# A change to a kernel

A Trainium2 kernel in raw Bass. Each change is traced through the code before it is run; then its result is given, and at the end why.

## The inputs

From the reference program:

~~~python
D_MODEL = 1024
BATCH = 1
SEQ = 256
DEPTH = 2
GRID_W = 64
HEAD_DIM = 64
ATTN_HEADS = 8
ATTN_KV_HEADS = 2
ATTN_WIDTH = ATTN_HEADS * HEAD_DIM
KV_WIDTH = ATTN_KV_HEADS * HEAD_DIM
HY_HEADS = 4
HY_WIDTH = HY_HEADS * HEAD_DIM
HY_ORDER = 2
FN_GROUPS = 4
FN_WIDTH = FN_GROUPS * HEAD_DIM
D_MIX = ATTN_WIDTH + HY_WIDTH + FN_WIDTH
HY_PROJ = (HY_ORDER + 1) * HY_WIDTH
IN_COLS = ATTN_WIDTH + 2 * KV_WIDTH + HY_PROJ + FN_WIDTH
Q_BLOCK = 128
ROPE_THETA = 10000.0
SHORT_CONV = 3
HY_BANDS = 8
HY_POS_FEATS = 1 + 2 * HY_BANDS
HY_FILTER_WIDTH = 64
HY_FILTERS = HY_ORDER * 2 * HY_WIDTH
HY_FAST_DECAY_PCT = 0.3
HY_SLOW_DECAY_PCT = 1.5
HY_DECAY_TARGET = 1e-2
PEER_KEYS = 128
PEER_EXPERTS = PEER_KEYS * PEER_KEYS
PEER_HEADS = 8
PEER_DK = 256
PEER_TOPK = 16
PEER_TOKEN_BLOCK = 128
EPS = 1e-6
kernel_name = 'hybrid_attn_hyena_fnet_peer_encoder'
_drawn_inputs = setup_inputs
def setup_inputs(seed: int = 0) -> dict:
    key = jax.random.key(seed)
    ks = jax.random.split(key, 32)
    def nrm(k, shape, scale):
        return jax.random.normal(k, shape, jnp.float32) * scale
    def gain(k, shape):
        return 1.0 + 0.02 * jax.random.normal(k, shape, jnp.float32)
    return {
        'x': nrm(ks[0], (BATCH, SEQ, D_MODEL), 1.0),
        'norm1_g': gain(ks[1], (DEPTH, D_MODEL)),
        'w_in': nrm(ks[2], (DEPTH, D_MODEL, IN_COLS), D_MODEL ** -0.5),
        'q_norm_g': gain(ks[3], (DEPTH, HEAD_DIM)),
        'k_norm_g': gain(ks[4], (DEPTH, HEAD_DIM)),
        'hy_conv_w': nrm(ks[5], (DEPTH, SHORT_CONV, HY_PROJ), SHORT_CONV ** -0.5),
        'hy_conv_b': nrm(ks[6], (DEPTH, HY_PROJ), 0.02),
        'hy_w1': nrm(ks[7], (DEPTH, HY_POS_FEATS, HY_FILTER_WIDTH), HY_POS_FEATS ** -0.5),
        'hy_b1': nrm(ks[8], (DEPTH, HY_FILTER_WIDTH), 0.02),
        'hy_freq1': gain(ks[9], (DEPTH, HY_FILTER_WIDTH)),
        'hy_w2': nrm(ks[10], (DEPTH, HY_FILTER_WIDTH, HY_FILTER_WIDTH), HY_FILTER_WIDTH ** -0.5),
        'hy_b2': nrm(ks[11], (DEPTH, HY_FILTER_WIDTH), 0.02),
        'hy_freq2': gain(ks[12], (DEPTH, HY_FILTER_WIDTH)),
        'hy_w3': nrm(ks[13], (DEPTH, HY_FILTER_WIDTH, HY_FILTERS), HY_FILTER_WIDTH ** -0.5),
        'hy_bias': nrm(ks[14], (DEPTH, HY_ORDER, HY_WIDTH), 0.1),
        'fn_w': nrm(ks[15], (DEPTH, FN_GROUPS, HEAD_DIM, HEAD_DIM), HEAD_DIM ** -0.5),
        'fn_b': nrm(ks[16], (DEPTH, FN_WIDTH), 0.02),
        'mix_norm_g': gain(ks[17], (DEPTH, D_MIX)),
        'w_out': nrm(ks[18], (DEPTH, D_MIX, D_MODEL), D_MIX ** -0.5),
        'norm2_g': gain(ks[19], (DEPTH, D_MODEL)),
        'peer_w_query': nrm(ks[20], (DEPTH, D_MODEL, PEER_HEADS * PEER_DK), D_MODEL ** -0.5),
        'peer_sub_keys': nrm(ks[21], (DEPTH, 2, PEER_HEADS, PEER_KEYS, PEER_DK // 2), (PEER_DK // 2) ** -0.5),
        'peer_u': nrm(ks[22], (DEPTH, PEER_EXPERTS, D_MODEL), D_MODEL ** -0.5),
        'peer_v': nrm(ks[23], (DEPTH, PEER_EXPERTS, D_MODEL), PEER_HEADS ** -0.5),
        'final_g': gain(ks[24], (D_MODEL,)),
    }
def setup_inputs(seed=0):
    import zlib
    import numpy as np
    out = dict(_drawn_inputs(seed))
    spreads = {}
    factors = {'hy_freq2': 2.676, 'final_g': 2.815}
    for name, (base, spread) in spreads.items():
        noise = np.random.default_rng([zlib.crc32(name.encode()), seed]).standard_normal(out[name].shape)
        drawn = base * np.exp(spread * noise) if base else spread * noise
        out[name] = __import__('jax').numpy.asarray(drawn.astype(out[name].dtype))
    for name, factor in factors.items():
        out[name] = (out[name] * factor).astype(out[name].dtype)
    return out
~~~

## The kernel

This version passes the check below. Parts that the changes do not touch are left out, as marked.

~~~python
from contextlib import ExitStack
import concourse.bass as bass
from concourse import mybir
ALU = mybir.AluOpType
ACT = mybir.ActivationFunctionType
AX = mybir.AxisListType
F32 = mybir.dt.float32
F32R = mybir.dt.float32r
U32 = mybir.dt.uint32
P = 128
DEPTH = 2
SEQ = 256
D = 1024
TB = SEQ // P
DT = D // P
HEAD = 64
HEADS, KV_HEADS = 8, 2
# ... lines 18 to 24 left out
EPS = 1e-6
# ... lines 26 to 49 left out
XN = 19712
# ... lines 51 to 58 left out
B0, A0, O0, Q0, U0, V0, TILES = 0, 8, 16, 24, 40, 168, 296
# ... lines 60 to 66 left out
FNET_BANKS, ATTN_BANKS, HYENA_BANKS = ((4, 5), (6, 7)), ((1, 2), (3, 0)), ((4, 5), (6, 7))
# ... lines 68 to 73 left out
        self.sem, self.per_layer = sem, per_layer
def at(signal, layer, count):
    return signal.sem, layer * signal.per_layer + count
def hybrid_encoder(nc, x_in, w_proj, sub_keys, tab_u, tab_v, pvec, pmat, gain_qk, kconst, cfilter,
                   cdft, final_g, out):
    with ExitStack() as ctx:
        def sb(name, shape, dt=F32):
            return ctx.enter_context(nc.sbuf_tensor(name, shape, dt))
        def sig(name, per_layer):
            return Signal(ctx.enter_context(nc.semaphore(name)), per_layer)
# ... lines 84 to 96 left out
        small = sb("small", [P, 192])
        dist_abs = sb("dist_abs", [P, 4, P])
        sums = sb("sums", [P, 2, 2, SEQ])
        ps = ctx.enter_context(nc.psum_tensor("ps", [P, 8, 512], F32))
        x_hi, x_lo = x_hl[:, :, 0, :], x_hl[:, :, 1, :]
# ... lines 102 to 111 left out
        sin_r = kc[:, KC["sin"]:KC["sin"] + TB * HEAD].rearrange("p (b d) -> p b d", b=TB)
        neg_half = kc[:, KC["neg_half"]:KC["neg_half"] + 1]
        iota16 = kc[:, KC["iota16"]:KC["iota16"] + TOPK]
        def par(name, i=0, rows=P):
# ... lines 116 to 121 stand in the diff
        ms6 = small[:, 76:82]
        r6 = small[:, 82:88]
        ssg = small[:, 88:104]
        ms = small[:, 104:106]
        ms20 = small[:, 106:126]
        f_ms = small[:, 48:52]
        f_r = small[:, 52:56]
        f_n = small[:, 56:60]
# ... lines 130 to 150 left out
        xn = area(XN, 2048).rearrange("p (b d) -> p b d", b=TB)
# ... lines 152 to 202 left out
        half_used = sig("half_used", 2 * TILES)
# ... lines 204 to 215 left out
        f_root_done = sig("f_root_done", 1)
        f_scaled = sig("f_scaled", 1)
        spec_ready = sig("spec_ready", 4)
# ... lines 219 to 229 stand in the diff
        fn_m_done = sig("fn_m_done", 1)
        chan_done = sig("chan_done", 4)
        qkv_done = sig("qkv_done", TB)
        qk_sq = sig("qk_sq", 4)
# ... lines 234 to 268 left out
        out_first = sig("out_first", 1)
        out_added = sig("out_added", 12)
# ... lines 271 to 316 left out
        def _(sp):
# ... lines 318 to 417 left out
            sp.wait_ge(*at(whi_done, DEPTH - 1, (8192 + D) // SEQ))
            sp.wait_ge(*at(wlo_done, DEPTH - 1, (8192 + D) // SEQ))
            sp.dma_start(area(8192, D), final_g[:, :]).then_inc(fg_in.sem, 16)
            for b in range(TB):
                for h in range(2):
                    col = slice(h * 512, (h + 1) * 512)
                    sp.wait_ge(fin.sem, 2 * b + h + 1)
                    sp.dma_start(out[b * P:(b + 1) * P, col], xn[:, b, col]).then_inc(out_written.sem, 16)
# ... lines 426 to 434 left out
        def _(pe):
            mm, tr = nc.tensor.matmul, nc.tensor.transpose
            pe.wait_ge(const_in.sem, 16)
            for l in range(DEPTH):
# ... lines 439 to 441 left out
                def keep_clock(n, bank):
                    for _ in range(n):
                        mm(ps[:, bank, 0:P], ident, ident, start=True, stop=True)
# ... lines 445 to 448 left out
                def filter_layer_2(m, bank):
                    pe.wait_ge(*at(sine_done, m, 1))
                    mm(ps[:, bank, 0:256], fm[0:64, PM["w2"]:PM["w2"] + P], f_h1[0:64, :],
                       start=True, stop=True).then_inc(mlp_ready.sem, 1)
                def filter_taps(m, banks):
                    pe.wait_ge(*at(params_in, m, 16 * PARAM_PIECES))
                    pe.wait_ge(*at(sine_done, m, 2))
                    for n in range(2):
                        for b in range(TB):
                            rows = slice(64 * b, 64 * (b + 1))
                            last = mm(ps[:, banks[b] + n, :], f_h2[rows, b * P:(b + 1) * P],
# ... lines 460 to 462 left out
                def filter_norm(m, bank):
                    pe.wait_ge(*at(filt_total, m, 1))
                    for n in range(4):
                        last = mm(ps[:, bank, n:n + 1], f_total[:, n * P:(n + 1) * P], ones[:, 0:1], start=True, stop=True)
                    last.then_inc(f_norm_ready.sem, 1)
                def filter_spectrum(n, bank):
                    m, src = ((hcos, f_sum), (hsin, f_dif))[n // 2]
                    mm(ps[:, bank, :], m[:, n % 2, :], src[:, n % 2, :, :], start=True, stop=True)\
                        .then_inc(spec_ready.sem, 1)
                def fnet_matrix(m, bank):
                    pe.wait_ge(*at(params_in, m, 16 * PARAM_PIECES))
                    for n, name in enumerate(("bc", "bs")):
# ... lines 475 to 488 stand in the diff
                        for c in range(4 * h, 4 * h + 4):
                            bank = ps[:, c // 2, (c % 2) * 256:(c % 2) * 256 + 256]
                            col = slice((c % 4) * P, (c % 4 + 1) * P)
                            hi, lo = half(tab_hi, A0 + k, h)[:, col], half(tab_lo, A0 + k, h)[:, col]
                            mm(bank, hi, x_lo[:, k, :], start=(k == 0 and c % 2 == 0), stop=False,
                               skip_group_check=True)
                            mm(bank, hi, x_hi[:, k, :], start=False, stop=False, skip_group_check=True)
                            last = mm(bank, lo, x_hi[:, k, :], start=False, stop=(k == DT - 1), skip_group_check=True)
                        last.then_inc(half_used.sem, 1)
                def qkv(k):
                    pe.wait_ge(*at(h_hi, l, k + 1))
                    pe.wait_ge(*at(h_lo, l, k + 1))
                    for h in range(2):
                        in_halves(B0 + k, h)
                        hi, lo = half(tab_hi, B0 + k, h, 384), half(tab_lo, B0 + k, h, 384)
                        for b in range(TB):
                            tok = slice(b * P, (b + 1) * P)
                            bank = ps[:, 4 + 2 * b + h, 0:384]
                            mm(bank, x_hi[:, k, tok], lo, start=(k == 0), stop=False)
                            mm(bank, x_hi[:, k, tok], hi, start=False, stop=False)
                            last = mm(bank, x_lo[:, k, tok], hi, start=False, stop=(k == DT - 1))
                        last.then_inc(half_used.sem, 1)
                if l == 0:
# ... lines 512 to 523 left out
                    pe.wait_ge(*at(h_lo, l, DT))
# ... lines 525 to 550 left out
                pe.wait_ge(*at(h_lo, l, DT))
# ... lines 552 to 655 left out
                def output_tile(n, banks, before=None):
                    c, first, final = OUT_ORDER[n], n in (0, 2), n in (1, 5)
                    for h, b in ((h, b) for h in range(2) for b in range(TB)):
                        if b == 0:
                            in_halves(O0 + n, h)
                        hi, lo = half(tab_hi, O0 + n, h), half(tab_lo, O0 + n, h)
# ... lines 662 to 668 left out
                        if b == 1:
                            last.then_inc(half_used.sem, 1)
                def output_last():
                    for b in range(TB):
                        tok = slice(b * P, (b + 1) * P)
                        for n in (6, 7):
                            c = OUT_ORDER[n]
                            for h in range(2):
                                if b == 0:
                                    in_halves(O0 + n, h)
                                if n == 6 and HYENA_BANKS[b][h] == HYENA_SUMS:
                                    pe.wait_ge(*at(mean_sq, l, 4))
                                hi, lo = half(tab_hi, O0 + n, h), half(tab_lo, O0 + n, h)
# ... lines 682 to 685 left out
                                if b == 1:
                                    last.then_inc(half_used.sem, 1)
                        if b == 0:
                            last.then_inc(out_first.sem, 1)
# ... lines 690 to 715 left out
                output_tile(0, FNET_BANKS, {FNET_SUMS: ((mean_sq, 2),)})
# ... lines 717 to 724 left out
                output_tile(2, ATTN_BANKS, {ATTN_SUMS: ((mean_sq, 3),), 0: ((hyena_done, 2),)})
                for n in range(3, 6):
                    output_tile(n, ATTN_BANKS)
                pe.wait_ge(*at(out_added, l, 4))
                pe.wait_ge(*at(hyena_sq, l, 1))
                group_sums(4, 6, HYENA_SUMS)
# ... lines 731 to 742 stand in the diff
                            tile = part * 8 + h * 4 + c
# ... lines 744 to 753 stand in the diff
                for part, b in ((0, 0), (0, 1), (1, 0), (1, 1)):
                    if (part, b) == (0, 1):
                        pe.wait_ge(*at(query_dve, l, 2))
                    if (part, b) == (1, 0):
                        pe.wait_ge(*at(query_dve, l, 4))
                    for c in range(8 * part, 8 * part + 8):
                        last = mm(ps[:, 4 * b + c // 4, (c % 4) * P:(c % 4 + 1) * P],
# ... lines 761 to 764 left out
                def u_tile(i, s, signal, offset):
                    j = i * 4 + s
                    bank = ps[:, s // 2, (s % 2) * 256:(s % 2) * 256 + 256]
                    for h in range(2):
                        pe.wait_ge(*at(signal, l, j * 2 + offset + h + 1))
                        for k in range(4):
                            col = slice(k * P, (k + 1) * P)
                            hi, lo = half(tab_hi, s, h)[:, col], half(tab_lo, s, h)[:, col]
                            mm(bank, hi, x_lo[:, 4 * h + k, :], start=(h + k == 0), stop=False)
                            mm(bank, hi, x_hi[:, 4 * h + k, :], start=False, stop=False)
                            last = mm(bank, lo, x_hi[:, 4 * h + k, :], start=False, stop=(h + k == 4))
                        last.then_inc(half_used.sem, 1)
                def u_tile_joint(i, s, signal, offset):
                    j = i * 4 + s
                    for h in range(2):
                        pe.wait_ge(*at(signal, l, j * 2 + offset + h + 1))
                        for k in range(4):
                            col = slice(k * P, (k + 1) * P)
                            hi, lo = half(tab_hi, s, h)[:, col], half(tab_lo, s, h)[:, col]
                            mm(ps[:, s, :], hi, x_hl[:, 4 * h + k, :, :].rearrange("p a t -> p (a t)"),
                               start=(h + k == 0), stop=False, skip_group_check=True)
                            last = mm(ps[:, s, 0:256], lo, x_hi[:, 4 * h + k, :], start=False, stop=(h + k == 4),
                                      skip_group_check=True)
                        last.then_inc(half_used.sem, 1)
# ... lines 789 to 833 left out
                def v_product(i, first, final):
                    for s in range(4):
# ... lines 836 to 841 left out
                        for h, b in order:
                            if b == 0:
                                pe.wait_ge(*at(lo_dve, l, j * 2 + LO_V + h + 1))
                            hi, lo = half(tab_hi, s, h), half(tab_lo, s, h)
                            tok = slice(b * P, (b + 1) * P)
                            bank = ps[:, 4 + 2 * b + h, :]
                            mm(bank, w_hi[:, s % 2, tok], lo, start=(first and s == 0), stop=False,
                               skip_group_check=True)
                            mm(bank, w_hi[:, s % 2, tok], hi, start=False, stop=False, skip_group_check=True)
                            last = mm(bank, w_lo[:, s % 2, tok], hi, start=False, stop=last_tile,
                                      skip_group_check=True)
                            if b == 1:
                                last.then_inc(half_used.sem, 1)
# ... lines 855 to 879 left out
        def _(act):
            fn = nc.scalar.activation
            act.wait_ge(table_kept.sem, 1)
            fn(small[:, 125:126], small[:, 124:125], ACT.Square)
            for l in range(DEPTH):
                def upper(n, h, width=512):
                    if n >= 2:
                        act.wait_ge(*at(half_used, l, 2 * n - 2 if n in (A0, A0 + 1) else 2 * n + h - 3))
                    if h == 0:
                        act.wait_ge(*at(raw_in[n % 4], l, 16 * (n // 4 + 1)))
                    fn(half(tab_hi, n, h, width), half(raw, n, h, width), ACT.Copy).then_inc(hi_done.sem, 1)
                def square_sums():
                    for b in range(TB):
# ... lines 893 to 903 stand in the diff
                    act.wait_ge(*at(spec_ready, l, n + 1))
                    fn(spec_part[:, n, :], ps[:, bank, :], ACT.Copy).then_inc(part_done.sem, 1)
                def first_upper(h):
                    act.wait_ge(*at(half_used, l, h - 3))
# ... lines 908 to 922 left out
                def sine(m, n):
                    act.wait_ge(*at(sine_arg, m, n + 1))
                    rows = slice(0, (64, P)[n])
                    fn((f_h1, f_h2)[n][rows, :], arg[rows, :], ACT.Sin).then_inc(sine_done.sem, 1)
                def filter_squares(m, b):
                    act.wait_ge(*at(filt_done, m, b + 1))
                    fn(filt_sq[:, b, :, :, :], filt[:, b, :, :, :], ACT.Square).then_inc(filt_sq_done.sem, 1)
# ... lines 930 to 944 left out
                act.wait_ge(*at(half_used, l, 2 * (B0 + DT)))
                for h, b in ((1, 0), (1, 1), (0, 0), (0, 1)):
# ... lines 947 to 949 left out
                    fn(rope[:, start:start + cols], ps[:, 4 + 2 * b + h, 0:cols], ACT.Square).then_inc(qk_sq.sem, 1)
# ... lines 951 to 954 left out
                fn(ms20, ss20, ACT.Sqrt, bias=HEAD * EPS).then_inc(qk_sqrt.sem, 1)
# ... lines 956 to 960 left out
                for b in range(TB):
                    for g in range(KV_HEADS):
                        start = b * 640 + A_W + g * HEAD
                        last = fn(k_twice[:, b, g, :, :], rope[:, start:start + HEAD].rearrange("p (a d) -> p a d", a=1)
                                  .broadcast_to([P, 2, HEAD]), ACT.Copy,
                                  scale=r20[:, 10 * b + HEADS + g:10 * b + HEADS + g + 1])
# ... lines 967 to 969 left out
                for g, dst in ((3, k_t), (0, q_t[:, 0:2, :]), (1, q_t[:, 2:4, :])):
                    act.wait_ge(*at(qkT_ready, l, (2, 3, 0, 1)[g]))
                    fn(dst, ps[:, 4 + g, :].rearrange("p (k t) -> p k t", k=2), ACT.Copy,
                       scale=1.0 if g == 3 else float(HEAD) ** 0.5).then_inc(qkT_done.sem, 1)
                upper(13, 0)
                upper(13, 1)
                def exponentials(u):
                    act.wait_ge(*at(max_done, l, u + 1))
                    for s in range(4):
                        head = 10 * (u // 2) + 2 * s + u % 2
                        last = fn(probs[u][:, s, :],
                                  ps[:, UNIT_BANKS[u] + s // 2, (s % 2) * 256:(s % 2) * 256 + 256], ACT.Exp,
                                  bias=nmx[:, 4 * u + s:4 * u + s + 1], scale=r20[:, head:head + 1],
                                  accum_out=rs[:, 4 * u + s:4 * u + s + 1])
# ... lines 984 to 991 left out
                act.wait_ge(*at(half_used, l, 2 * (A0 + DT)))
                def channels_taken(g):
                    if g == 3:
                        fn(fn_u, ps[:, 3, :].rearrange("p (k t) -> p k t", k=2), ACT.Copy).then_inc(chan_done.sem, 1)
                    else:
                        fn(p_t[:, 2 * g:2 * g + 2, 1:257], ps[:, g, :].rearrange("p (k t) -> p k t", k=2),
                           ACT.Copy).then_inc(chan_done.sem, 1)
                def z_transposed(o):
                    act.wait_ge(*at(zT_ready, l, o + 1))
                    fn(z_t, ps[:, 0, :].rearrange("p (b c) -> p b c", b=TB), ACT.Copy).then_inc(zT_done.sem, 1)
# ... lines 1002 to 1008 left out
                def probs_transposed(u):
                    act.wait_ge(*at(pT_ready, l, u + 1))
                    fn(probs_t[:, u, 0, :, :], ps[:, UNIT_BANKS[u], :].rearrange("p (s q) -> p s q", q=P),
                       ACT.Copy).then_inc(pT_act.sem, 1)
                def attention_out(b):
                    act.wait_ge(*at(attn_ready, l, 2 * b + 2))
                    fn(mixed_sq[:, 0:4, b * P:(b + 1) * P], ps[:, 3, :].rearrange("p (k q) -> p k q", k=4),
                       ACT.Square).then_inc(attn_sq.sem, 1)
                    for k in range(4):
                        last = fn(x_hi[:, k, b * P:(b + 1) * P], ps[:, 3, k * P:(k + 1) * P], ACT.Copy,
                                  scale=par("gm", k))
# ... lines 1020 to 1029 left out
                for b in range(TB):
                    act.wait_ge(*at(fn1_ready, l, b + 1))
                    fn(fn_p[:, b, :, :, :], ps[:, 3 - b, :].rearrange("p (q m c) -> p q m c", q=2, m=2),
                       ACT.Copy).then_inc(fn1_done.sem, 1)
# ... lines 1034 to 1041 left out
                for q in range(2):
                    last = fn(fn_u[:, q, :], ps[:, 4, q * 256:(q + 1) * 256], ACT.Identity, bias=par("fb", q))
                last.then_inc(fn2_done.sem, 1)
                act.wait_ge(*at(fn2_done, l, 1))
                for q in range(2):
                    last = fn(x_hi[:, 6 + q, :], fn_u[:, q, :], ACT.Copy, scale=par("gm", 6 + q))
                last.then_inc(mix_hi.sem, 1)
                fn(mixed_sq[:, 6:8, :], fn_u, ACT.Square).then_inc(fnet_sq.sem, 1)
# ... lines 1050 to 1055 left out
                fn(mixed_sq[:, 4:6, :], conv[:, 0:2, :], ACT.Square).then_inc(hyena_sq.sem, 1)
                for q in range(2):
                    last = fn(x_hi[:, 4 + q, :], conv[:, q, :], ACT.Copy, scale=par("gm", 4 + q))
                last.then_inc(mix_hi.sem, 1)
                output_upper(4)
                for n in range(5, 8):
                    output_upper(n)
# ... lines 1063 to 1075 stand in the diff
                for g in range(4):
                    fn(query_t[:, 2 * g:2 * g + 2, :], ps[:, g, :].rearrange("p (k t) -> p k t", k=2),
                       ACT.Copy).then_inc(query_act.sem, 1)
                for n in range(Q0 + 10, U0 + 1):
# ... lines 1080 to 1083 left out
                for g in range(4):
                    act.wait_ge(*at(scores_ready, l, (3, 4, 7, 8)[g]))
                    fn(scores[:, 1, 4 * g:4 * g + 4, :], ps[:, 4 + g, :].rearrange("p (k n) -> p k n", k=4),
                       ACT.Copy).then_inc(scores_act.sem, 1)
                def u_upper(i, s):
                    for h in range(2):
                        act.wait_ge(*at(half_used, l, i * 8 + 2 * (U0 + s) + h - 3))
                        if h == 0:
                            act.wait_ge(*at(raw_in[s], l, i * 16 + 16 * (U0 // 4 + 1)))
                        fn(half(tab_hi, s, h), half(raw, s, h), ACT.Copy).then_inc(hi_done.sem, 1)
                def gelu(n, bank):
                    act.wait_ge(*at(half_used, l, n * 4 + 2 * U0 + 4))
                    fn(work[:, bass.ds(2 * n, 2), :], ps[:, bank, :].rearrange("p (k t) -> p k t", k=2),
# ... lines 1097 to 1115 left out
                def gelu_in_place(n, bank):
                    act.wait_ge(*at(summed, l, n - GATE0 // 2 + 1))
                    fn(ps[:, 2 * bank:2 * bank + 2, 0:256], sums[:, bank, :, :], ACT.Gelu).then_inc(gelu_done.sem, 1)
# ... lines 1119 to 1126 left out
                def one_hot_j(i, s, first):
# ... lines 1128 to 1130 left out
                    fn(onehot[:, 0, 1, :, :], dist_abs[:, :, :], ACT.Relu, scale=-1.0, bias=1.0).then_inc(hot_j_act.sem, 1)
# ... lines 1132 to 1163 left out
                def weight_upper(i, s):
                    fn(w_hi[:, s % 2, :], work[:, i * 4 + s, :], ACT.Copy).then_inc(whi_done.sem, 1)
                def v_quad(i, first=False):
                    for s in range(4):
                        for h in range(2):
                            act.wait_ge(*at(half_used, l, i * 8 + 2 * (V0 + s) + h - 3))
# ... lines 1170 to 1173 left out
                            fn(half(tab_hi, s, h), half(raw, s, h), ACT.Copy).then_inc(hi_done.sem, 1)
# ... lines 1175 to 1194 left out
            for n in range(2 * TB):
                act.wait_ge(last_added.sem, n + 1)
                fn(x_lo[:, 2 * n:2 * n + 2, :], x[:, n // 2, (n % 2) * 512:(n % 2 + 1) * 512]
                   .rearrange("p (k t) -> p k t", k=2), ACT.Square, scale=D ** -0.5,
                   accum_out=ss20[:, n:n + 1]).then_inc(last_sq.sem, 1)
        @block.gpsimd
        def _(pool):
            tt = nc.gpsimd.tensor_tensor
            pool.wait_ge(const_in.sem, 16)
            for l in range(DEPTH):
                def inverse_root(n, dst, src, width):
                    pool.wait_ge(*at(mean_sq, l, n))
                    tt(dst, src, neg_half.broadcast_to([P, width]), ALU.pow).then_inc(inv_root.sem, 1)
                def lower(n, h, width=512):
                    if n >= 2:
                        pool.wait_ge(*at(half_used, l, 2 * n - 2 if n in (A0, A0 + 1) else 2 * n + h - 3))
# ... lines 1211 to 1218 left out
                if l:
                    pool.wait_ge(*at(xn_done, l, TB))
# ... lines 1221 to 1243 left out
                for n in range(A0, A0 + DT):
# ... lines 1245 to 1248 left out
                for n in range(O0, O0 + 2):
# ... lines 1250 to 1252 left out
                for n in range(O0 + 2, Q0):
                    if n == O0 + 4:
# ... lines 1255 to 1258 left out
                for b in range(TB):
                    inverse_root(5 + b, rinv[:, b:b + 1], ms[:, b:b + 1], 1)
                def u_lower(i):
                    for s in range(4):
                        for h in range(2):
                            pool.wait_ge(*at(half_used, l, i * 8 + 2 * (U0 + s) + h - 3))
                            pool.wait_ge(*at(hi_done, l, i * 8 + 2 * (U0 + s) + h + 1))
                            tt(half(tab_lo, s, h), half(raw, s, h), half(tab_hi, s, h).bitcast(F32),
                               ALU.subtract).then_inc(lo_pool.sem, 1)
# ... lines 1268 to 1274 stand in the diff
                pool.wait_ge(*at(topk_done, l, 1))
                set_ones(CAND, P * SEQ).then_inc(unit_set.sem, 1)
                nc.gpsimd.memset(area(GATE0 * SEQ, UNIT_A - GATE0 * SEQ), 1.0).then_inc(unit_set.sem, 1)
# ... lines 1278 to 1288 left out
            for b in range(TB):
                pool.wait_ge(last_mean.sem, b + 1)
                tt(rinv[:, b:b + 1], ms[:, b:b + 1], neg_half, ALU.pow).then_inc(last_root.sem, 1)
        @block.vector
        def _(dve):
            v = nc.vector
            v.memset(small[:, 124:125], 0.0).then_inc(table_kept.sem, 1)
            for b in range(TB):
                dve.wait_ge(x_landed[b].sem, 16)
                v.memset(small[:, 126 + b:127 + b], 0.0).then_inc(layer_done.sem, 1)
            dve.wait_ge(const_in.sem, 16)
            count = [0]
            for l in range(DEPTH):
# ... lines 1302 to 1305 left out
                def norm_scale():
                    dve.wait_ge(*at(sq_sum, l, 2))
                    v.tensor_scalar(ms, ss, 1.0 / D, EPS, ALU.mult, ALU.add).then_inc(mean_sq.sem, 1)
                    dve.wait_ge(*at(inv_root, l, 1))
                    for b in range(TB):
                        v.tensor_scalar(xn[:, b, :], x[:, b, :], rinv[:, b:b + 1], None, ALU.mult)\
# ... lines 1312 to 1320 stand in the diff
                    rows = (64, P)[n]
                    dve.wait_ge(*at(mlp_ready, m, n + 1))
                    v.tensor_scalar(arg[0:rows, :], ps[0:rows, bank, 0:256], par(("b1", "b2")[n], rows=rows),
                                    par(("f1", "f2")[n], rows=rows), ALU.add, ALU.mult).then_inc(mlp_taken.sem, 1)
                    dve.wait_ge(*at(mlp_taken, m, n + 1))
                def sine_turns(n):
                    rows = (64, P)[n]
                    link(v.tensor_scalar(turns[0:rows, :], arg[0:rows, :], INV_2PI, ROUND, ALU.mult, ALU.add))
                    link(v.tensor_scalar(turns[0:rows, :], turns[0:rows, :], ROUND, None, ALU.subtract))
                def sine_argument(n):
                    rows = (64, P)[n]
                    for part in TWO_PI:
                        link(v.scalar_tensor_tensor(arg[0:rows, :], turns[0:rows, :], -part, arg[0:rows, :],
                                                    ALU.mult, ALU.add))
                    v.tensor_scalar(arg[0:rows, :], arg[0:rows, :], SIN_MAX, -SIN_MAX, ALU.min, ALU.max)\
                        .then_inc(sine_arg.sem, 1)
                def filter_decay(m, b, bank):
                    dve.wait_ge(*at(taps_ready, m, b + 1))
                    v.tensor_tensor(filt[:, b, :, :, :].rearrange("p o e c -> p (o e) c"),
                                    ps[:, bank:bank + 2, :].rearrange("p k (e c) -> p (k e) c", c=256),
                                    decay[:, b:b + 1, :].broadcast_to([P, 4, 256]), ALU.mult)\
# ... lines 1342 to 1348 left out
                def filter_total(m):
                    dve.wait_ge(*at(filt_sq_done, m, TB))
                    link(v.tensor_tensor(filt_sq[:, 0, :, :, :], filt_sq[:, 0, :, :, :], filt_sq[:, 1, :, :, :], ALU.add))
                    v.tensor_tensor(f_total.rearrange("p (o c) -> p o c", o=2), filt_sq[:, 0, :, 0, :],
                                    filt_sq[:, 0, :, 1, :], ALU.add).then_inc(filt_total.sem, 1)
                def filter_mean(m, bank):
                    dve.wait_ge(*at(f_norm_ready, m, 1))
                    v.tensor_scalar(f_ms, ps[:, bank, 0:4], EPS, None, ALU.add).then_inc(f_mean.sem, 1)
                def filter_scale(m):
# ... lines 1358 to 1362 left out
                    v.tensor_tensor(hb, hb, f_n, ALU.mult).then_inc(f_scaled.sem, 1)
# ... lines 1364 to 1459 left out
                def softmax_scale(u):
# ... lines 1461 to 1463 left out
                    v.tensor_tensor(probs[u], probs[u],
                                    rrs[:, 4 * u:4 * u + 4].rearrange("p (s a) -> p s a", a=1)
                                    .broadcast_to([P, 4, 256]), ALU.mult).then_inc(probs_done.sem, 1)
# ... lines 1467 to 1471 left out
                def mixed_lower(n, parts):
                    dve.wait_ge(*at(mix_hi, l, n))
                    for k, tok, src in parts:
                        last = v.scalar_tensor_tensor(x_lo[:, k, tok], src, par("gm", k),
                                                      x_hi[:, k, tok].bitcast(F32), ALU.mult, ALU.subtract)
# ... lines 1477 to 1479 left out
                def lower(n, h):
                    dve.wait_ge(*at(half_used, l, 2 * n + h - 3))
                    dve.wait_ge(*at(hi_done, l, 2 * n + h + 1))
                    v.tensor_tensor(half(tab_lo, n, h), half(raw, n, h), half(tab_hi, n, h).bitcast(F32),
                                    ALU.subtract).then_inc(lo_dve.sem, 1)
                def group_mean(n, g, width, bank):
# ... lines 1486 to 1497 stand in the diff
                            v.scalar_tensor_tensor(x[:, b, h * 512:(h + 1) * 512], ps[:, banks[b][h], :],
                                                   r6[:, 2 * g + b:2 * g + b + 1], x[:, b, h * 512:(h + 1) * 512],
                                                   ALU.mult, ALU.add).then_inc(out_added.sem, 1)
                rope3 = rope.rearrange("p (b n) -> p b n", b=TB)
                def sines(n, parts):
                    for bank, b, first, heads in parts:
# ... lines 1504 to 1508 left out
                        for e in range(2):
                            last = v.tensor_tensor(dst[:, :, :, e, :], src[:, :, :, 1 - e, :], sin[:, :, :, e, :], ALU.mult)
                    last.then_inc(sines_done.sem, 1)
                    dve.wait_ge(*at(sines_done, l, n))
                def turned(parts):
                    for bank, b, first, heads in parts:
                        qk = ps[:, bank, 0:heads * HEAD]
                        last = v.tensor_tensor(qk, qk, cos_g[:, b, first * HEAD:(first + heads) * HEAD], ALU.mult)
                    link(last)
                    for bank, b, first, heads in parts:
                        start = b * 640 + first * HEAD
                        last = v.tensor_tensor(rope[:, start:start + heads * HEAD], ps[:, bank, 0:heads * HEAD],
                                               rot[:, start:start + heads * HEAD], ALU.add)
# ... lines 1522 to 1525 left out
                dve.wait_ge(*at(half_used, l, 2 * (B0 + DT)))
# ... lines 1527 to 1532 left out
                for b in range(TB):
                    v.tensor_reduce(ss20[:, 10 * b:10 * b + 10], rope3[:, b, :].rearrange("p (n d) -> p n d", d=HEAD),
                                    AX.X, ALU.add).then_inc(qk_mean.sem, 1)
# ... lines 1536 to 1565 left out
                group_mean(2, 0, A_W, ATTN_SUMS)
                add_group(0, 2, FNET_BANKS)
                hyena_gate(1)
# ... lines 1569 to 1591 stand in the diff
                dve.wait_ge(*at(half_used, l, 2 * U0))
                for g in range(4):
                    v.tensor_copy(query_t[:, 8 + 2 * g:10 + 2 * g, :],
                                  ps[:, 4 + g, :].rearrange("p (k t) -> p k t", k=2)).then_inc(query_dve.sem, 1)
# ... lines 1596 to 1647 left out
                def u_lower_half(i, s, h):
                    dve.wait_ge(*at(half_used, l, i * 8 + 2 * (U0 + s) + h - 3))
# ... lines 1650 to 1684 left out
                def sum_pair(n, bank):
                    dve.wait_ge(*at(half_used, l, n * 4 + 2 * U0 + 4))
                    v.tensor_reduce(sums[:, bank, :, :],
                                    ps[:, 2 * bank:2 * bank + 2, :].rearrange("p k (a t) -> p k t a", a=2),
                                    AX.X, ALU.add).then_inc(summed.sem, 1)
                def gate_pair(n, bank, groups):
# ... lines 1691 to 1693 left out
                    v.tensor_tensor(pair, ps[:, 2 * bank:2 * bank + 2, 0:256], pair, ALU.mult).then_inc(gated.sem, 1)
# ... lines 1695 to 1734 left out
                def v_lower(i, s, h):
                    dve.wait_ge(*at(half_used, l, i * 8 + 2 * (V0 + s) + h - 3))
# ... lines 1737 to 1798 left out
                if l + 1 < DEPTH:
                    dve.wait_ge(*at(first_block, l, 2))
                    for b in range(TB):
                        if b == 1:
                            dve.wait_ge(*at(half_used, l, 2 * TILES))
                        v.tensor_tensor(x[:, b, :], ps[:, 4 + 2 * b:6 + 2 * b, :].rearrange("p k n -> p (k n)"),
                                        x[:, b, :], ALU.add).then_inc(layer_done.sem, 1)
                    dve.wait_ge(*at(layer_done, l, 2 * TB))
            for b in range(TB):
                for h in range(2):
                    col = slice(h * 512, (h + 1) * 512)
                    dve.wait_ge(*(at(half_used, DEPTH - 1, 2 * TILES - 1 + h) if b else at(first_block, DEPTH - 1, h + 1)))
                    v.tensor_tensor(x[:, b, col], ps[:, 4 + 2 * b + h, :], x[:, b, col], ALU.add)\
                        .then_inc(last_added.sem, 1)
            def last_average(b):
                dve.wait_ge(last_sq.sem, 2 * b + 2)
                v.scalar_tensor_tensor(ms[:, b:b + 1], ss20[:, 2 * b:2 * b + 1], EPS, ss20[:, 2 * b + 1:2 * b + 2],
                                       ALU.add, ALU.add).then_inc(last_mean.sem, 1)
# ... lines 1817 to 1928 left out
~~~

## The check

Each version is built for the chip and then run in the instruction-level simulator with its race detector on. The run must end, and the outputs must be finite and agree with the reference within bounds. A version can fail by a data race, a semaphore race, a deadlock, NaN or inf, wrong values, a read of memory that it has not written, or a refusal by the build. The simulator fills memory that was never written with NaN and refuses most reads of bytes that still belong to an earlier tile. The race detector takes semaphore waits and drains, with what follows from them, as order. Queue order serves between TensorE's matmuls and transposes, except in the row-tile case below; on another engine it does not order a compute instruction's write after an earlier compute instruction's read, whatever the distance. It also counts as data races, when nothing orders them, two engines on one PSUM bank and 32-partition quadrant, reads included; two matmuls from different row tiles of one tiling mode into one bank and quadrant; and two Pool instructions in which different Q7 cores both read or both write the same 16 partitions, the cores being counted from each operand's start partition. A wait on an engine's compute instruction covers its earlier compute instructions. Most reads of SBUF or PSUM bytes last written under another tensor's name are refused, padding included.

## Change 1, to the kernel above

~~~diff
--- before.py
+++ after.py
@@ -116,6 +116,7 @@
             return pv[0:rows, PV[name] + i:PV[name] + i + 1]
         ss = small[:, 0:2]
         rinv = small[:, 2:4]
+        ss4 = small[:, 60:64]
         ss20 = small[:, 4:24]
         r20 = small[:, 24:44]
         mx, nmx, rs, rrs = (small[:, c:c + 16] for c in range(128, 192, 16))
@@ -219,11 +220,11 @@
         part_done = sig("part_done", 4)
         spec_done = sig("spec_done", 1)
         rope_tab_done = sig("rope_tab_done", 1)
-        sq_sum = sig("sq_sum", 4)
+        sq_sum = sig("sq_sum", 6)
         mean_sq = sig("mean_sq", 6)
         inv_root = sig("inv_root", 6)
         xn_done = sig("xn_done", 2 * TB)
-        xT_ready = sig("xT_ready", 8)
+        xT_ready = sig("xT_ready", 16)
         h_hi = sig("h_hi", 16)
         h_lo = sig("h_lo", 16)
         fn_m_ready = sig("fn_m_ready", 1)
@@ -475,14 +476,15 @@
                         last = mm(ps[:, bank, n * 256:(n + 1) * 256], fc[:, CF[name]:CF[name] + P],
                                   fm[:, PM["fw"]:PM["fw"] + 256], start=True, stop=True)
                     last.then_inc(fn_m_ready.sem, 1)
-                def transpose_x(done, first):
+                def transpose_x(done, first, fillers=0):
                     for b in range(TB):
                         pe.wait_ge(*at(xn_done, l, done + b + 1))
                         for k in range(DT):
-                            last = tr(ps[:, first + k // 2, (k % 2) * 256 + b * P:(k % 2) * 256 + (b + 1) * P],
+                            last = tr(ps[:, first + k % 4, (k // 4) * 256 + b * P:(k // 4) * 256 + (b + 1) * P],
                                       xn[:, b, k * P:(k + 1) * P], ident)
-                            if b == 1 and k % 2:
+                            if b == 1:
                                 last.then_inc(xT_ready.sem, 1)
+                        keep_clock(fillers, 1)
                 def channels(k):
                     for h in range(2):
                         in_halves(A0 + k, h)
@@ -731,12 +733,13 @@
                 pe.wait_ge(*at(mix_lo, l, 4))
                 output_last()
                 pe.wait_ge(*at(out_added, l, 8))
-                keep_clock(16, 1)
-                transpose_x(2, 4)
+                keep_clock(10, 1)
+                transpose_x(2, 4, 3)
                 for n in range(16):
                     part, k = n // 8, n % 8
                     pe.wait_ge(*at(h_hi, l, DT + k + 1))
-                    pe.wait_ge(*at(h_lo, l, DT + (DT if part else k + 1)))
+                    if n:
+                        pe.wait_ge(*at(h_lo, l, DT + (DT if part else k + 1)))
                     for h in range(2):
                         in_halves(Q0 + n, h)
                         for c in range(4):
@@ -744,10 +747,12 @@
                             bank = ps[:, tile // 2, (tile % 2) * 256:(tile % 2) * 256 + 256]
                             col = slice(c * P, (c + 1) * P)
                             hi, lo = half(tab_hi, Q0 + n, h)[:, col], half(tab_lo, Q0 + n, h)[:, col]
-                            mm(bank, hi, x_lo[:, k, :], start=(k == 0 and c % 2 == 0), stop=False,
+                            mm(bank, hi, x_hi[:, k, :], start=(k == 0 and c % 2 == 0), stop=False,
                                skip_group_check=True)
-                            mm(bank, hi, x_hi[:, k, :], start=False, stop=False, skip_group_check=True)
-                            last = mm(bank, lo, x_hi[:, k, :], start=False, stop=(k == DT - 1), skip_group_check=True)
+                            mm(bank, lo, x_hi[:, k, :], start=False, stop=False, skip_group_check=True)
+                            if n == 0 and h == 0 and c == 0:
+                                pe.wait_ge(*at(h_lo, l, DT + 1))
+                            last = mm(bank, hi, x_lo[:, k, :], start=False, stop=(k == DT - 1), skip_group_check=True)
                         last.then_inc(half_used.sem, 1)
                 pe.wait_ge(*at(subk_in, l, 16))
                 pe.wait_ge(*at(query_act, l, 4))
@@ -893,11 +898,12 @@
                         act.wait_ge(*at(layer_done, l, b + 1))
                         fn(x_lo[:, b * 4:(b + 1) * 4, :], x[:, b, :].rearrange("p (k t) -> p k t", k=4), ACT.Square,
                            accum_out=ss[:, b:b + 1]).then_inc(sq_sum.sem, 1)
-                def transposed_upper(gain, ready, first):
+                def transposed_upper(gain, done, first):
                     for k in range(DT):
-                        if k % 2 == 0:
-                            act.wait_ge(*at(xT_ready, l, ready + k // 2 + 1))
-                        fn(x_hi[:, k, :], ps[:, first + k // 2, (k % 2) * 256:(k % 2) * 256 + 256], ACT.Copy,
+                        act.wait_ge(*at(xT_ready, l, done + k + 1))
+                        if k >= 4:
+                            act.wait_ge(*at(h_lo, l, done + k - 3))
+                        fn(x_hi[:, k, :], ps[:, first + k % 4, (k // 4) * 256:(k // 4) * 256 + 256], ACT.Copy,
                            scale=par(gain, k)).then_inc(h_hi.sem, 1)
                 def spectrum_part(n, bank):
                     act.wait_ge(*at(filt_sq_done, l, TB))
@@ -1063,13 +1069,14 @@
                 upper(Q0, 0)
                 upper(Q0, 1)
                 act.wait_ge(*at(half_used, l, 2 * Q0))
-                for b in range(TB):
-                    act.wait_ge(*at(out_added, l, 8 + 2 * b + 2))
-                    fn(x_lo[:, b * 4:(b + 1) * 4, :], x[:, b, :].rearrange("p (k t) -> p k t", k=4), ACT.Square,
-                       accum_out=ss[:, b:b + 1]).then_inc(sq_sum.sem, 1)
+                for n in range(2 * TB):
+                    act.wait_ge(*at(out_added, l, 8 + n + 1))
+                    fn(x_lo[:, 2 * n:2 * n + 2, :], x[:, n // 2, (n % 2) * 512:(n % 2 + 1) * 512]
+                       .rearrange("p (k t) -> p k t", k=2), ACT.Square, scale=D ** -0.5,
+                       accum_out=ss4[:, n:n + 1]).then_inc(sq_sum.sem, 1)
                 upper(Q0 + 1, 0)
                 upper(Q0 + 1, 1)
-                transposed_upper("g2", 4, 4)
+                transposed_upper("g2", 8, 4)
                 for n in range(Q0 + 2, Q0 + 10):
                     upper(n, 0)
                     upper(n, 1)
@@ -1268,7 +1275,7 @@
                 def set_ones(start, end):
                     tt(area(start, P), ones, ones, ALU.mult)
                     return nc.gpsimd.memset(area(start + P, end - start - P), 1.0)
-                pool.wait_ge(*at(xT_ready, l, 8))
+                pool.wait_ge(*at(xT_ready, l, 16))
                 set_ones(UNIT_A, CAND).then_inc(unit_set.sem, 1)
                 with pool.Fori(0, EARLY // 4) as i:
                     u_lower(i)
@@ -1312,9 +1319,8 @@
                             .then_inc(xn_done.sem, 1)
                 def transposed_lower(gain, done, bank, first=0, end=DT):
                     for k in range(first, end):
-                        if k % 2 == 0:
-                            dve.wait_ge(*at(h_hi, l, done + k + 2))
-                        v.scalar_tensor_tensor(x_lo[:, k, :], ps[:, bank + k // 2, (k % 2) * 256:(k % 2) * 256 + 256],
+                        dve.wait_ge(*at(h_hi, l, done + k + 1))
+                        v.scalar_tensor_tensor(x_lo[:, k, :], ps[:, bank + k % 4, (k // 4) * 256:(k // 4) * 256 + 256],
                                                par(gain, k), x_hi[:, k, :].bitcast(F32), ALU.mult, ALU.subtract)\
                             .then_inc(h_lo.sem, 1)
                 def sine_taken(m, n, bank):
@@ -1486,12 +1492,15 @@
                     dve.wait_ge(*at(group_ready, l, n))
                     v.tensor_scalar(ms6[:, 2 * g:2 * g + 2], ps[:, bank, 0:2], 1.0 / width, EPS, ALU.mult,
                                     ALU.add).then_inc(mean_sq.sem, 1)
-                def add_group(n, g, banks):
-                    dve.wait_ge(*(at(out_first, l, 1) if n == 2 else at(half_used, l, 2 * (O0 + (2, 6)[n]))))
+                def add_group(n, g, banks, blocks=(0, 1)):
+                    if n < 2:
+                        dve.wait_ge(*at(half_used, l, 2 * (O0 + (2, 6)[n])))
+                    elif blocks[0] == 0:
+                        dve.wait_ge(*at(out_first, l, 1))
                     dve.wait_ge(*at(inv_root, l, 2 + n))
                     if n:
                         dve.wait_ge(*at(out_added, l, 4 * n))
-                    for b in range(TB):
+                    for b in blocks:
                         for h in range(2):
                             if n == 2 and b == 1:
                                 dve.wait_ge(*at(half_used, l, 2 * Q0 - 1 + h))
@@ -1569,23 +1578,26 @@
                 mixed_lower(4, [(4 + q, slice(0, SEQ), conv[:, q, :]) for q in range(2)])
                 add_group(1, 0, ATTN_BANKS)
                 group_mean(3, 1, HY_W, HYENA_SUMS)
+                def block_mean(b):
+                    dve.wait_ge(*at(sq_sum, l, 2 + 2 * b + 2))
+                    v.scalar_tensor_tensor(ms[:, b:b + 1], ss4[:, 2 * b:2 * b + 1], EPS, ss4[:, 2 * b + 1:2 * b + 2],
+                                           ALU.add, ALU.add).then_inc(mean_sq.sem, 1)
+                def block_scale(b):
+                    dve.wait_ge(*at(out_added, l, 8 + 2 * b + 2))
+                    dve.wait_ge(*at(inv_root, l, 5 + b))
+                    v.tensor_scalar(xn[:, b, :], x[:, b, :], rinv[:, b:b + 1], None, ALU.mult).then_inc(xn_done.sem, 1)
+                add_group(2, 1, HYENA_BANKS, (0,))
                 lower(Q0, 0)
                 lower(Q0, 1)
-                add_group(2, 1, HYENA_BANKS)
-                def block_mean(b):
-                    dve.wait_ge(*at(sq_sum, l, 3 + b))
-                    v.tensor_scalar(ms[:, b:b + 1], ss[:, b:b + 1], 1.0 / D, EPS, ALU.mult, ALU.add).then_inc(mean_sq.sem, 1)
-                def block_scale(b):
-                    dve.wait_ge(*at(inv_root, l, 5 + b))
-                    v.tensor_scalar(xn[:, b, :], x[:, b, :], rinv[:, b:b + 1], None, ALU.mult).then_inc(xn_done.sem, 1)
-                dve.wait_ge(*at(out_added, l, 12))
                 block_mean(0)
+                add_group(2, 1, HYENA_BANKS, (1,))
+                block_scale(0)
                 block_mean(1)
-                block_scale(0)
                 block_scale(1)
+                transposed_lower("g2", 8, 4, 0, 2)
                 lower(Q0 + 1, 0)
                 lower(Q0 + 1, 1)
-                transposed_lower("g2", 8, 4)
+                transposed_lower("g2", 8, 4, 2, DT)
                 for n in range(Q0 + 2, U0):
                     lower(n, 0)
                     lower(n, 1)
~~~

### Trace

1. The hunks in order.
 - `ss4 = small[:, 60:64]` is a new view into `small`.
 - `sq_sum` goes from 4 to 6 per layer, `xT_ready` from 8 to 16.
 - `transpose_x(done, first, fillers=0)` puts chunk k in bank `first + k % 4`, column half `k // 4`. It signals for every k at b = 1 and adds `keep_clock(fillers, 1)` after each b.
 - The tail before the query has `keep_clock(10, 1)` and `transpose_x(2, 4, 3)`. The n = 0 wait on `h_lo` moves inside the loop, and the matmul order becomes hi·x_hi, lo·x_hi, hi·x_lo.
 - Activation: `transposed_upper` waits per k, with an `h_lo` wait for k >= 4. The second-norm squares run in four pieces into `ss4`.
 - Pool: the wait on `xT_ready` becomes 16.
 - Vector: `transposed_lower` waits per k, `add_group` takes `blocks`, and `block_mean` / `block_scale` are reordered. `lower(Q0, ·)` moves between the two blocks, and `transposed_lower("g2")` is split 0..2 and 2..8.

2. Semaphore totals. `sq_sum` gets 2 from `square_sums` and 4 from the new loop, so 6. `norm_scale` waits for 2. `block_mean(b)` waits for 2+2b+2, giving 4 and 6. `xT_ready` gets 8 per transposition, twice, so 16. The first `transposed_upper` call is in omitted lines; its `done` is presumably 0, and the second is 8. `mean_sq` is still incremented once per block, 5th and 6th, matching `inverse_root(5 + b, ...)`. `xn_done` is 2+2, matching `done + b + 1` = 3, 4. `out_added` is 4+4+4 = 12.

3. Is `small[:, 60:64]` free? The printed views are ss 0:2, rinv 2:4, ss20 4:24, r20 24:44, f_ms/f_r/f_n 48:60, ms6/r6 76:88, ssg 88:104, ms 104:106, ms20 106:126, 124:128 singles and 128:192. Columns 60:76 have no printed user; lines 122-150 are partly omitted and may name one. No printed line conflicts. ms20 covers 106:126 and the table probe 124:125, which is unchanged.

4. Bank bits in `transpose_x`. Each fp32 transpose may behave as a first matmul and clears bits, not data, so k and k+4 sharing a bank loses nothing. Bank 4 now holds k = 0 and k = 4. Does PE write a bank that another engine reads? At b = 1, k = 0 signals xT 9, and Activation may read bank 4 at once. PE then writes k = 1, 2, 3 into banks 5, 6, 7 and k = 4 into bank 4. The suspicion is a collision between `fn(x_hi[:, 0, :], ps[:, 4, 0:256])` and the k = 4 transpose into bank 4, columns 384:512.

5. The transpose for k = 4, b = 1 is preceded by only `pe.wait_ge(*at(xn_done, l, done + b + 1))`, outside the k loop. Nothing between k = 0 and k = 4 waits on `h_hi` or `h_lo`. Activation's read for k = 0 waits for `xT_ready` at `done + 1`, which is reached when transpose k = 0 completes. Hence the read of bank 4 is ordered after k = 0 but neither before nor after k = 4's transpose. In the old mapping k = 0 and 1 filled bank 4 and the signal came after k = 1, so no later transpose touched the bank; the new mapping loses that.

6. Does some other edge order them? Activation for k = 0 waits for xT = done+1 only. In the query phase it has just done `upper(Q0 + 1, ...)`, whose waits are `half_used` at 2(Q0+1)+h-3, at most 2·Q0, long passed, and a raw load. None of them concerns the transposes. PE's own waits before b = 1 are for `xn_done`, met by `block_scale(1)`. So the read overlaps: the transpose of k = 4 follows three transposes later, while an activation over 256 columns lasts far longer. The Trainium skill's PSUM page states that two engines on one bank and 32-partition quadrant collide even on disjoint columns, and the check counts this as a data race.

7. Can Activation be late enough to escape? At layer 0's first transposition the bank base is in omitted lines, but `transpose_x`, `transposed_upper` and `transposed_lower` all use the same mapping, so the same pattern occurs there. In time, Activation may be delayed by other work; a detector that works on order still finds no edge between read k = 0 and transpose k = 4. PE has no wait at all between them. The vector read `ps[:, bank + 0, 0:256]` for k = 0 waits for `h_hi` done+1, and is likewise unordered with transpose k = 4.

8. The added `h_lo` wait in `transposed_upper`: for k = 4 it waits `done + 1`, i.e. Vector finished reading bank 4 for k = 0. That orders Activation against Vector in one bank. For Vector at k = 4, it waits `h_hi` done+5. Vector k = 0 reads bank 4 while Activation reads bank 5: separate. This protects the two readers from each other and leaves PE's write uncovered.

9. Deadlock check for that wait. Activation k = 4 needs `h_lo` done+1, supplied by `transposed_lower("g2", 8, 4, 0, 2)` before `lower(Q0 + 1, 0)`. k = 6 needs done+3, from the second call. `lower(Q0 + 1, 0)` needs `hi_done`, given by `upper(Q0 + 1, 0)`, issued before `transposed_upper`; its `half_used` value 2·Q0-1 is past. No cycle. In the first norm Vector's calls are omitted.

10. Second norm order. `add_group(2, 1, HYENA_BANKS, (0,))` gives `out_added` 10; squares n = 0, 1 then run, after `half_used` 2·Q0. `block_mean(0)` waits sq_sum 4, satisfied without block 1, since n = 2 comes later. For (1,) the call still waits `inv_root` 4 and `out_added` 8, plus `half_used` 2·Q0-1+h. `block_scale(0)` waits out_added 10. `block_mean(1)` waits sq_sum 6. The scale D**-0.5 before Square yields x²/D, so adding the parts and EPS gives the same mean. `ss4[:, 2b:2b+1]` is a legal [P, 1] operand.

11. Fillers use bank 1: `keep_clock(3, 1)` after b = 0 and b = 1. Bank 1 is HYENA-free at that point in the tail: HYENA_BANKS are 4 to 7, and ATTN bank 1 was read before `out_added` 8. The query then writes bank 1 with a start on c % 2 == 0, in PE order. In the first norm fillers = 0.

12. Transposes for b = 0 write banks 4 to 7 after `xn_done` 3. `block_scale(0)` is after `add_group(2, ..., (1,))` on Vector, whose last read of banks 6, 7 completed before? The PE wait on `xn_done` 3 covers earlier Vector instructions, and the check's rule says a wait covers them. Ordered.

13. Query order. At n = 0, h = 0, c = 0, hi·x_hi and lo·x_hi run before the `h_lo` wait, so x_lo[:, 0] is read only afterwards. For k >= 1 the wait is as before. The accumulation sum is unchanged; the start on even c clears the bank once, first for that bank.

14. Forecast: the counts, means and waits hold, but the bank mapping lets PE write chunk k+4 into a bank that Activation (and then Vector) is reading for chunk k, with no edge between them. This occurs in the very first `transpose_x` and again at each later one, on the schedule the code naturally gives. A data race, a PSUM bank conflict, should be reported first.

Verdict before the run: it fails with a data race (chance of passing: 4 in 100).

### Result

The version failed with a data race.

~~~text
PsumBankConflict: PSUM bank conflict (core 0): Activation READ(ps) and the earlier PE WRITE(ps) both use PSUM bank 0, partitions 0-31, and nothing orders them: the earlier instruction is PE instruction #19 and engine Activation is only synchronized with PE instructions through #15.
Prior Instruction I-1079 :  PE Matmult out=[dt.float32@ps_set+384:[[4096, 128], [1, 128]]] in=[dt.float32@kc_set:[[658, 128], [1, 128]], dt.float32@work_set+21248:[[32768, 128], [1, 128]]] start_tensor_calc=True stop_tensor_calc=True is_transpose=True tile_size=(128, 128) tile_position=(0, 0)  update:S[xT_ready]++1
Current Instruction I-6261 : ACT Activation wait:S[xT_ready]>=1 out=[dt.float32r@x_hl_set:[[4096, 128], [1, 256]]] in=[dt.float32@ps_set:[[4096, 128], [1, 256]], 0, dt.float32@pv_set:[[58, 128], [1, 1]], 0] func=ActivationFunctionType.Copy  update:S[h_hi]++1
~~~

## Trying a fix

Step 5 found it: PE #19, writing `ps`+384 from `work`+21248, is the k = 4, b = 1 transpose into bank 0; Activation's wait `xT_ready`>=1 reaches only #15, k = 0. Each read must wait for its bank's later chunk; one wait serves both norms.

~~~diff
--- before.py
+++ after.py
@@ -901,5 +901,5 @@
                 def transposed_upper(gain, done, first):
                     for k in range(DT):
-                        act.wait_ge(*at(xT_ready, l, done + k + 1))
+                        act.wait_ge(*at(xT_ready, l, done + min(k + 5, DT)))
                         if k >= 4:
                             act.wait_ge(*at(h_lo, l, done + k - 3))
~~~

Chunk k's read now follows transpose k + 4, the last write to that bank, and Vector inherits the order through `h_hi`. No total changes, and PE does not wait for these reads while it transposes. The open risk is the `h_lo` wait for k >= 4 in the first norm: Vector's calls there are left out and might close a cycle. Another user of `small[:, 60:64]` in left-out lines is possible too. Both seem less likely than a pass. Chance of passing: 77 in 100.

The patched version passed the check.

The run confirms that `min(k + 5, DT)` cures the fault: each chunk k below 4 is read only after transpose k + 4. The try's sentence on chunk k holds for those four alone; chunks 4 to 7 are the last writes to their banks, and their wait stays at `done + DT`. It was not run on a chip. No added order is spare: the wait for 5 is the first count that covers bank 0's last write in this issue order. It gives up the overlap of Activation's first read with transposes k = 1 to 4. The cycle feared in left-out lines did not appear. Another place is `transpose_x`, with a wait at b = 1 before each k >= 4 on the `h_lo` count of chunk k - 4; no run tested that.

## Why change 1 failed

The check's rule decides the case: two engines on one PSUM bank and 32-partition quadrant, reads included, need an order, even at disjoint columns. Before the change, `first + k // 2` filled a bank with two consecutive chunks, and `if b == 1 and k % 2` signalled only after the second, so the count followed the bank's last write. A chip would be harmed too where the accesses overlap: the Trainium skill's PSUM page gives `PSUM_COLLISION` and mostly wrong reads.

The trace in hindsight. The forecast was right, and steps 4 and 5 decided it. Step 6 miscounts with "follows three transposes later": k = 4 is the fourth after k = 0, with three between. Its "lasts far longer" has no printed timing behind it, and the missing order decides without it. Step 2's guess that `done` is "presumably 0" in the first call fits the printed wait, and the first bank that step 7 left open is 0. Step 3's free columns 60:76 rest on left-out lines; the patched version keeps `ss4` and passed, so the check finds no fault there. The same pass bears out step 9, whose first-norm calls on Vector are left out.

To carry over. When a change remaps chunks to PSUM banks, list each bank's writes in issue order and check that each one in the bank and 32-partition quadrant of a read on another engine is ordered either before that read, by the count the reader waits for, or after it, by a wait of the writer, because disjoint columns still conflict.
